# A change to a kernel

A Trainium2 kernel in Tile. Each change is traced through the code before it is run; then its result is given, and at the end why.

## The inputs

From the reference program:

~~~python
D_MODEL = 1024
BATCH = 1
SEQ = 256
DEPTH = 2
BLOCK = 128
EPS = 1e-6
NEG = -1e30
MLA_HEADS = 8
MLA_Q_RANK = 256
MLA_KV_RANK = 128
MLA_NOPE = 64
MLA_ROPE = 32
MLA_V = 64
MLA_WIDTH = MLA_HEADS * MLA_V
ROPE_THETA = 10000.0
SWA_HEADS = 8
SWA_KV_HEADS = 2
SWA_GROUP = SWA_HEADS // SWA_KV_HEADS
SWA_HEAD_DIM = 64
SWA_WINDOW = 128
SWA_WIDTH = SWA_HEADS * SWA_HEAD_DIM
SWA_KV_WIDTH = SWA_KV_HEADS * SWA_HEAD_DIM
DIFF_HEADS = 4
DIFF_HEAD_DIM = 64
DIFF_WIDTH = DIFF_HEADS * 2 * DIFF_HEAD_DIM
REL_BUCKETS = 32
REL_MAX_DIST = 128
REL_HEADS = SWA_HEADS + DIFF_HEADS
N_BRANCH = 3
IN_SPLITS = (MLA_Q_RANK, MLA_KV_RANK, MLA_ROPE, MLA_WIDTH,
             SWA_WIDTH, SWA_KV_WIDTH, SWA_KV_WIDTH, SWA_WIDTH,
             DIFF_WIDTH, DIFF_WIDTH, DIFF_WIDTH, DIFF_WIDTH,
             N_BRANCH * D_MODEL)
IN_COLS = sum(IN_SPLITS)
DEPTH_2 = 1
GRID_W = 64
CTX_LEN = 256
NA_HEAD_DIM = 64
N_NA_HEADS = (D_MODEL // 2) // NA_HEAD_DIM
NA_WIN_H = 8
NA_WIN_W = 16
def setup_inputs(seed=0):
    out = dict(first_inputs(seed))
    for name, value in second_inputs(seed + 1).items():
        if name != "x":
            out[name + "_2"] = value
    return out
def setup_inputs(seed=0):
    import zlib
    import numpy as np
    out = dict(_drawn_inputs(seed))
    spreads = {}
    factors = {'g_q': 2.696, 'sink': 8.0, 'g_post2_2': 4.34, 'na_rpb_2': 7.704}
    for name, (base, spread) in spreads.items():
        noise = np.random.default_rng([zlib.crc32(name.encode()), seed]).standard_normal(out[name].shape)
        drawn = base * np.exp(spread * noise) if base else spread * noise
        out[name] = jnp.asarray(drawn.astype(out[name].dtype))
    for name, factor in factors.items():
        out[name] = (out[name] * factor).astype(out[name].dtype)
    return out
~~~

## The kernel

This version passes the check below. Parts that the changes do not touch are left out, as marked.

~~~python
import math
from contextlib import ExitStack
import numpy as np
import concourse.bass as bass
import concourse.tile as tile
from concourse import mybir
from concourse._compat import with_exitstack
F32 = mybir.dt.float32
F32R = mybir.dt.float32r
U32 = mybir.dt.uint32
AF = mybir.ActivationFunctionType
ALU = mybir.AluOpType
AX = mybir.AxisListType
PSUM = bass.MemoryType.PSUM
P = 128
S = 256
D = 1024
KC = D // P
EPS = 1e-6
NEG = -1e30
HID = 2752
E = 16
CAP = 32
SL = 704
RAW = 1024
NRAW = 5
NSPL = 3
POOL_EVERY = 2
NL = 5
NW2 = 5
NW3 = 4
STAGE = None
def _fm(w, c0, n):
    return w[:, c0:c0 + n].reshape(-1, P, n).transpose(1, 0, 2).reshape(P, -1)
def _tm(w, k0, k1, c0, n):
    return w[k0 * P:k1 * P, c0:c0 + n].reshape(k1 - k0, P, n).transpose(1, 0, 2).reshape(P, -1)
def _tiles1(l, w_ada, w_in, w_uq, w_ukv, w_o, w_out):
    out = []
    def add(key, n, fn):
        out.append(((l,) + key, n, fn))
# ... lines 41 to 45 left out
    def uq(k):
        w = w_uq[l]
        r = w.reshape(256, 8, 96)[:, :, 64:96].reshape(256, 8, 2, 16)[:, :, ::-1].reshape(256, 256)
        return np.concatenate([w, r], axis=1)[k * P:(k + 1) * P]
# ... lines 50 to 52 left out
    def fm(name, c0, nt, perm=False):
        for i in range(nt):
            if perm:
                def mk(i=i):
                    w = w_in[l][:, c0:c0 + 512].reshape(D, 2, 4, 64).transpose(0, 2, 1, 3).reshape(D, 512)
                    return _fm(w, i * P, P)
            else:
                def mk(i=i):
                    return _fm(w_in[l], c0 + i * P, P)
            add((name, i), 1024, mk)
    def tm(name, c0):
        for h in range(4):
            add((name, h), 1024, lambda h=h: _tm(w_in[l], 2 * h, 2 * h + 2, c0, 512))
    fm("za", 416, 4)
    fm("qb", 928, 4, True)
    fm("kvb", 1440, 2)
    fm("zb", 1696, 4)
# ... lines 70 to 82 left out
FM2 = (("qn", 0), ("kn", 512), ("qh", 1536), ("zf", 2048), ("zb", 2560))
TM2 = (("vn", 1024), ("ih", 3072), ("gh", 3584))
def _tiles2(w_mod, w_in, w_out, w_router):
    out = []
    def add(key, n, fn):
        out.append((("m",) + key, n, fn))
# ... lines 89 to 102 left out
def _all_tiles(a=None):
    g = (lambda n: a[n]) if a is not None else (lambda n: None)
    t = []
    for l in range(2):
        t += _tiles1(l, g("w_ada"), g("w_in"), g("w_uq"), g("w_ukv"),
                     (g("w_o_mla"), g("w_o_swa"), g("w_o_diff")), g("w_out"))
    one = (lambda n: a[n][0]) if a is not None else (lambda n: None)
    t += _tiles2(one("w_mod_2"), one("w_in_2"), one("w_out_2"), one("w_router_2"))
    return t
def _offsets():
    off, o = {}, 0
    for key, n, _ in _all_tiles():
        off[key] = (o, n)
        o += n * P
    return off, o
def _pack_weights(a):
    off, tot = _offsets()
    flat = np.empty(tot, np.float32)
    for key, n, fn in _all_tiles(a):
        o, _ = off[key]
        flat[o:o + n * P] = np.ascontiguousarray(fn()).reshape(-1)
    return flat
WD_MAIN = 10 * 4 * 512
WD_ROW = WD_MAIN + 1536
# ... lines 127 to 141 left out
COLS = (("c", 8), ("c2", 8), ("cctx", 8), ("b_ada", 48), ("g_pre", 16), ("g_post", 16), ("g_q", 4), ("g_kv", 2),
        ("g_sub", 2), ("b_mod", 48), ("g_pre1", 8), ("g_post1", 8), ("g_pre2", 8), ("g_post2", 8), ("hgn", 1),
        ("lb", 8))
def _col_offsets():
    off, o = {}, 0
    for n, w in COLS:
        off[n] = (o, o + w)
        o += w
    return off, o
def _pack_cols(a):
    src = dict(c=a["c"], c2=a["c_2"], cctx=a["c_ctx_2"], b_ada=a["b_ada"], g_pre=a["g_pre"], g_post=a["g_post"],
               g_q=a["g_q"], g_kv=a["g_kv"], g_sub=a["g_sub"], b_mod=a["b_mod_2"], g_pre1=a["g_pre1_2"],
               g_post1=a["g_post1_2"], g_pre2=a["g_pre2_2"], g_post2=a["g_post2_2"], hgn=a["hg_norm_2"],
               lb=a["hg_lb_logits_2"])
    return np.ascontiguousarray(np.concatenate([np.asarray(src[n]).reshape(-1, P).T for n, _ in COLS], axis=1))
def _pack_rows(a):
    return np.ascontiguousarray(np.concatenate([np.asarray(a[n]).reshape(-1) for n in
                                                ("sink", "lam_q1", "lam_k1", "lam_q2", "lam_k2")])[None, :])
def _t5_bucket(rel):
    bounds = (1, 2, 3, 4, 5, 6, 7, 8, 12, 16, 23, 32, 46, 64, 91)
    n = np.abs(rel)
    return np.where(rel > 0, 16, 0) + np.searchsorted(np.array(bounds), n, side="right")
CST = (("ident", 128), ("tokid", 2))
# ... lines 165 to 167 left out
CSTS = (CST, CST1, CST2, CST3)
def _cst_offsets(cst=CST):
    off, o = {}, 0
    for n, w in cst:
        off[n] = (o, o + w)
        o += w
    return off, o
# ... lines 175 to 201 left out
    same = (p[:, None] // 32) == (p[None, :] // 32)
# ... lines 203 to 218 left out
    def __init__(self, hi, lo):
        self.hi, self.lo = hi, lo
    def __getitem__(self, i):
        return Op(self.hi[i], self.lo[i])
    def r(self, pat, **kw):
        return Op(self.hi.rearrange(pat, **kw), self.lo.rearrange(pat, **kw))
# ... lines 225 to 230 left out
)
LAYOUT2 = (
    (("f0", 512), ("f1", 512), ("qh", 512), ("kk0", 512), ("kk0", 512)),
    (("sp0", 1024), ("sp1", 1024), ("kpT0", 512)),
    (("kk1", 512), ("kk1", 512), ("qd0", 512), ("qd0", 512), ("d1s0", 512)),
    (("qd1", 512), ("qd1", 512), ("d1s1", 512), ("kp0", 512), ("kp1", 512)),
    (("ihx", 1024), ("am0", 512), ("am1", 512), ("kpT1", 512)),
)
class Carve:
    def __init__(self, big, pool, layout):
        self.big, self.pool, self.places, self.turn = big, pool, {}, {}
        for c, row in enumerate(layout):
            o = 0
            for tag, n in row:
                self.places.setdefault(tag, []).append((c, o, n))
                o += n
            assert o <= HID
    def tile(self, shape, dt, name=None, tag=None, bufs=None):
        if tag not in self.places:
            return self.pool.tile(shape, dt, name=name, tag=tag, bufs=bufs)
        k = self.turn.get(tag, 0)
        self.turn[tag] = k + 1
        c, o, n = self.places[tag][k % len(self.places[tag])]
        size = math.prod(shape[1:])
        assert size <= n and shape[0] == P
        v = self.big[c][:, o:o + size]
        if dt != F32:
            v = v.bitcast(dt)
        if len(shape) == 2:
            return v
        d = "abcd"[:len(shape) - 1]
        return v.rearrange("p (%s) -> p %s" % (" ".join(d), " ".join(d)), **dict(zip(d, shape[1:])))
@with_exitstack
def tile_kernel(ctx, tc, x_d, ctx_d, wf_d, wg_d, wu_d, wd_d, cols_d, rows_d, relb_d, rpb_d, cst_d, cst1_d, cst2_d, cst3_d, out_d):
    nc = tc.nc
    OFF, _ = _offsets()
    CO, ncol = _col_offsets()
    KO = {}
    for g in CSTS:
        KO.update(_cst_offsets(g)[0])
    persist = ctx.enter_context(tc.tile_pool(name="persist", bufs=1))
    small = ctx.enter_context(tc.tile_pool(name="small", bufs=4))
    mw1 = ctx.enter_context(tc.tile_pool(name="mw1", bufs=NL))
    t1 = ctx.enter_context(ExitStack())
    right = t1.enter_context(ExitStack())
    wr = right.enter_context(tc.tile_pool(name="wr", bufs=NRAW, side="right"))
    ws = right.enter_context(tc.tile_pool(name="ws", bufs=NSPL, side="right"))
    mid = right.enter_context(tc.tile_pool(name="mid", bufs=1, side="right"))
    left = t1.enter_context(ExitStack())
    wA = left.enter_context(tc.tile_pool(name="wA", bufs=1))
    pmm = ctx.enter_context(tc.tile_pool(name="pmm", bufs=3, space=PSUM))
    psc = ctx.enter_context(tc.tile_pool(name="psc", bufs=3, space=PSUM))
    ptp = ctx.enter_context(tc.tile_pool(name="ptp", bufs=2, space=PSUM))
    cols = persist.tile([P, ncol], F32, name="cols")
    nc.sync.dma_start(cols, cols_d)
    X = persist.tile([P, 2, D], F32, name="X")
    cst = persist.tile([P, P + 2], F32, name="cst")
    nc.sync.dma_start(cst, cst_d)
    ident = cst[:, 0:P]
    big = [mw1.tile([P, HID], F32, name="big%d" % i, tag="mw") for i in range(NL)]
    w1 = Carve(big, wA, LAYOUT1)
    cst1 = w1.tile([P, 640], F32, name="cst1", tag="cst1")
    def K(t, n):
        return t[:, KO[n][0]:KO[n][1]]
    def col(n, a=0, b=None):
        o0, o1 = CO[n]
        return cols[:, o0 + a:(o1 if b is None else o0 + b)]
    mhalf = persist.tile([P, 16], F32, name="mhalf")
    nc.vector.memset(mhalf, -0.5)
    ones = persist.tile([P, 1], F32, name="ones")
    nc.vector.memset(ones, 1.0)
    cnt = {"n": 0}
    def uid(s):
        cnt["n"] += 1
        return "%s_%d" % (s, cnt["n"])
    def st(n, nm="s", dt=F32, p=P):
        return small.tile([p, n], dt, name=uid(nm), tag="%s%d" % (nm, n))
    def dump(src):
        nc.sync.dma_start(out_d.rearrange("o (t p) d -> p (o t) d", p=P), src)
    def mm(ps, a, b, start, stop):
        nc.tensor.matmul(ps, a.hi, b.hi, start=start, stop=False)
        nc.tensor.matmul(ps, a.hi, b.lo, start=False, stop=False)
        nc.tensor.matmul(ps, a.lo, b.hi, start=False, stop=stop)
    def f32mm(ps, a, b, start=True, stop=True):
        nc.tensor.matmul(ps, a, b, start=start, stop=stop)
    def rstd(ss, n, scale=1.0, nm="rs"):
        w = ss.shape[1]
        v = st(w, nm)
        nc.vector.tensor_scalar(v, ss, scale / n, EPS, ALU.mult, ALU.add)
        nc.gpsimd.tensor_tensor(v, v, mhalf[:ss.shape[0], :w], ALU.pow)
        return v
    def ps_of(pool, tag):
        def f():
            return pool.tile([P, 512], F32, name=uid(tag), tag=tag)
        return f
    ps_mm, ps_sc, ps_tp = ps_of(pmm, "mm"), ps_of(psc, "sc"), ps_of(ptp, "tp")
    def load_raw(key):
        o, n = OFF[key]
        t = wr.tile([P, RAW], F32, name=uid("w"), tag="w")
        nc.sync.dma_start(t[:, :n], bass.AP(wf_d.tensor, wf_d.offset + o, [[n, P], [1, n]]))
        return t[:, :n]
    def split_to(dst, src):
        nc.scalar.copy(dst.hi, src)
        nc.vector.tensor_tensor(dst.lo, src, dst.hi.bitcast(F32), ALU.subtract)
    later = []
    def step():
        if later:
            if next(later[0], None) is None:
                later.pop(0)
                step()
    def W(key):
        cnt["w"] = cnt.get("w", 0) + 1
        if cnt["w"] % 2:
            step()
        t = load_raw(key)
        n = t.shape[1]
        hi = ws.tile([P, RAW], F32R, name=uid("wh"), tag="wh")[:, :n]
        lo = ws.tile([P, RAW], F32R, name=uid("wl"), tag="wl")[:, :n]
        nc.scalar.copy(hi, t)
        eng = nc.gpsimd if POOL_EVERY and cnt["w"] % POOL_EVERY == 0 else nc.vector
        eng.tensor_tensor(lo, t, hi.bitcast(F32), ALU.subtract)
        return Op(hi, lo)
    def fm_alloc(pool, tag, n, bufs=2):
        out = []
        for i in range(n // 4):
            hi = pool.tile([P, 4, S], F32R, name=uid(tag), tag=tag + "h", bufs=bufs)
            lo = pool.tile([P, 4, S], F32R, name=uid(tag), tag=tag + "l", bufs=bufs)
            out += [Op(hi[:, j], lo[:, j]) for j in range(4)]
        return out
    def silu_cols(src, n):
        th = st(n, "sc")
        nc.scalar.activation(th, src, AF.Tanh, scale=0.5)
        nc.vector.tensor_scalar(th, th, 1.0, 0.5, ALU.add, ALU.mult)
        r = persist.tile([P, n], F32, name=uid("silc"))
        nc.vector.tensor_tensor(r, th, src, ALU.mult)
        return r
# ... lines 367 to 369 left out
    def mod_group(keys, jobs):
        accs = [w1.tile([P, D], F32, name=uid("macc"), tag="macc", bufs=2) for _ in jobs]
        for k, key in enumerate(keys):
            yield True
            w = load_raw(key)
            for (c, _, _), acc in zip(jobs, accs):
                if k == 0:
                    nc.vector.tensor_scalar(acc, w, c[:, 0:1], None, ALU.mult)
                else:
                    nc.vector.scalar_tensor_tensor(acc, w, c[:, k:k + 1], acc, ALU.mult, ALU.add)
        for (_, out, bias), acc in zip(jobs, accs):
            tp = ps_tp()
            for i in range(8):
                f32mm(tp[:, i:i + 1], acc[:, i * P:(i + 1) * P], ones)
            nc.vector.tensor_tensor(out, tp[:, 0:8], bias, ALU.add)
    def bcast_row(src, dst):
        for hf in range(2):
            tp = ps_tp()
            for i in range(4):
                f32mm(tp[:, i * P:(i + 1) * P], src[:, 4 * hf + i:4 * hf + i + 1].to_broadcast([P, P]), ident)
            nc.vector.tensor_copy(dst[:, hf * 512:(hf + 1) * 512], tp)
    modv = [persist.tile([P, 24], F32, name="mod%d" % l) for l in range(2)]
    m2 = persist.tile([P, 48], F32, name="m2")
    mc = persist.tile([P, 16], F32, name="mc")
    def mods1(l, q):
        return mod_group([(l, "ada", q, k) for k in range(8)],
                  [(cact, modv[l][:, 8 * q:8 * q + 8], col("b_ada", 24 * l + 8 * q, 24 * l + 8 * q + 8))])
    def mods2(q):
        jobs = [(cact2, m2[:, 8 * q:8 * q + 8], col("b_mod", 8 * q, 8 * q + 8))]
        if q < 2:
            jobs.append((cactc, mc[:, 8 * q:8 * q + 8], col("b_mod", 8 * q, 8 * q + 8)))
        return mod_group([("m", "mod", q, k) for k in range(8)], jobs)
    def normalise(src, xn):
        ss = st(2, "ss")
        nc.scalar.activation(xn[:, 0], src[:, 0], AF.Square, accum_out=ss[:, 0:1])
        nc.vector.tensor_tensor_reduce(xn[:, 1], src[:, 1], src[:, 1], 1.0, 0.0, ALU.mult, ALU.add, accum_out=ss[:, 1:2])
        r = rstd(ss, D)
        nc.vector.tensor_scalar(xn[:, 0], src[:, 0], r[:, 0:1], None, ALU.mult)
        nc.scalar.mul(xn[:, 1], src[:, 1], r[:, 1:2])
    def transposed(xn, a, b, dst, pool):
        for i in range(0, KC, 2):
            tp = ps_tp()
            for j in range(2):
                for t in range(2):
                    nc.tensor.transpose(tp[:, j * S + t * P:j * S + (t + 1) * P], xn[:, t, (i + j) * P:(i + j + 1) * P],
                                        ident)
            for j in range(2):
                k = i + j
                s = tp[:, j * S:(j + 1) * S]
                f = pool.tile([P, S], F32, name=uid("h32"), tag="h32", bufs=2)
                nc.scalar.activation(dst[k].hi, s, AF.Identity, bias=b[:, k:k + 1], scale=a[:, k:k + 1])
                nc.vector.tensor_scalar(f, s, a[:, k:k + 1], b[:, k:k + 1], ALU.mult, ALU.add)
                nc.vector.tensor_tensor(dst[k].lo, f, dst[k].hi.bitcast(F32), ALU.subtract)
    def fm_proj(keys, hT, emit):
        for i in range(0, len(keys), 2):
            o = ps_mm()
            for j in range(2):
                w = W(keys[i + j]).r("p (k c) -> p k c", k=KC)
                for k in range(KC):
                    mm(o[:, j * S:(j + 1) * S], w[:, k], hT[k], k == 0, k == KC - 1)
            emit(i // 2, o.rearrange("p (j s) -> p j s", j=2))
    def tm_proj(keys, n, hT, emit):
        o = [ps_mm(), ps_mm()]
        for h, key in enumerate(keys):
            w = W(key).r("p (k c) -> p k c", k=2)
            for t in range(2):
                for k in range(2):
                    kk = 2 * h + k
                    mm(o[t][:, :n], hT[kk][:, t * P:(t + 1) * P], w[:, k], kk == 0, kk == KC - 1)
        for t in range(2):
            emit(t, o[t][:, :n])
    def ks(name, n, pre):
        return [pre + (name, i) for i in range(n)]
    def silu2(dst, ps):
        nc.scalar.activation(dst, ps, AF.Tanh, scale=0.5)
        nc.vector.scalar_tensor_tensor(dst, dst, 1.0, ps, ALU.add, ALU.mult)
    def finish():
        while later:
            step()
    nc.sync.dma_start(X, x_d.rearrange("o (t p) d -> p (o t) d", p=P))
    xn0 = wA.tile([P, 2, D], F32, name="xn0", tag="xn")
# ... lines 451 to 454 left out
    trow = nc.dram_tensor("rel_rows", [12, 512], F32, kind="Internal").ap()
    def rel_rows():
        relb = w1.tile([P, 12], F32, name="relb", tag="relb")
        nc.vector.memset(relb[32:33, 0:8], NEG)
        nc.vector.memset(relb[32:33, 8:12], 0.0)
        nc.sync.dma_start(relb[0:32], relb_d)
        onehot = w1.tile([P, 512], F32, name="onehot", tag="og")
        nc.sync.dma_start(onehot, cst1_d[:, 640:1152])
        tps = ps_tp()
        f32mm(tps[:12], relb[:33], onehot[:33])
        tsb = w1.tile([P, 512], F32, name="tsb", tag="rp")
        nc.vector.tensor_copy(tsb[:12], tps[:12])
        nc.sync.dma_start(trow, tsb[:12])
    def rel_tile(h):
        t = w1.tile([P, 384], F32, name=uid("rel"), tag="rel", bufs=2)
        nc.sync.dma_start(t, bass.AP(trow.tensor, trow.offset + h * 512, [[1, P], [1, 384]]))
        return t
    sink = persist.tile([P, 16], F32, name="sink")
    lam = persist.tile([P, 2], F32, name="lam")
    lam_init = [0.8 - 0.6 * math.exp(-0.3 * l) for l in range(2)]
    def lambdas():
        nc.sync.dma_start(sink, rows_d[:, 0:16].to_broadcast([P, 16]))
        rows = w1.tile([P, 512], F32, name="rows", tag="og")
# ... lines 478 to 490 left out
    def back(a):
        d = [list(x) for x in a.ap]
        return bass.AP(a.tensor, a.offset + (d[-1][1] - 1) * d[-1][0], d[:-1] + [[-d[-1][0], d[-1][1]]])
    def tiles_back(a):
        return back(a.rearrange("p j (t q) -> p (j t) q", t=2))
    def softmax_rows(sc, bias, sinkcol, half):
        mx = st(2, "mx")
        if bias is not None:
            for t in range(2):
                nc.vector.tensor_tensor_reduce(sc[:, t], sc[:, t], bias[:, (1 - t) * P:(1 - t) * P + S], 1.0, -3e38,
                                               ALU.add, ALU.max, accum_out=mx[:, t:t + 1])
        else:
# ... lines 503 to 509 left out
        p = w1.tile([P, 2, S], F32, name=uid("p"), tag="p", bufs=3)
        for t in range(2):
            nc.scalar.activation(p[:, t], sc[:, t], AF.Exp, bias=nm[:, t:t + 1], accum_out=sm[:, t:t + 1])
        if sinkcol is not None:
            es = st(2, "es")
            nc.scalar.activation(es, nm, AF.Exp, bias=sinkcol)
            nc.vector.tensor_tensor(sm, sm, es, ALU.add)
        r = st(2, "r")
# ... lines 518 to 521 left out
    def transpose_p(p, rev):
        tp = ps_tp()
        for kt in range(2):
            for t in range(2):
                nc.tensor.transpose(tp[:, kt * S + t * P:kt * S + (t + 1) * P], p[:, t, kt * P:(kt + 1) * P], ident)
        PT = w1.tile([P, 2, S], F32, name=uid("PT"), tag="PT", bufs=2)
        dst = PT.rearrange("p k (t q) -> p (k t) q", t=2)
        nc.scalar.copy(back(dst) if rev else dst, tp.rearrange("p (x q) -> p x q", x=4))
        return PT
    def layer1(l, xn, after_tok, before_out):
        L = (l,)
        md = modv[l]
        A = st(8, "modA")
        nc.vector.scalar_tensor_tensor(A, md[:, 8:16], 1.0, col("g_pre", 8 * l, 8 * l + 8), ALU.add, ALU.mult)
        B = md[:, 0:8]
        if xn is None:
            xn = w1.tile([P, 2, D], F32, name=uid("xn"), tag="xn")
# ... lines 539 to 541 left out
        cqT = w1.tile([P, 2, S], F32, name=uid("cqT"), tag="cqT")
        ckvT = w1.tile([P, S], F32, name=uid("ckvT"), tag="ckvT")
        ps_kr = ps_sc()
        def on_tok(t, ps):
            ss = st(2, "ss")
            u = w1.tile([P, 416], F32, name=uid("tok"), tag="tok", bufs=2)
# ... lines 548 to 559 left out
            nc.scalar.mul(u[:, 256:384], ps[:, 256:384], r[:, 1:2])
            tp = ps_tp()
            for i in range(3):
                nc.tensor.transpose(tp[:, i * P:(i + 1) * P], u[:, i * P:(i + 1) * P], ident)
# ... lines 564 to 570 left out
        def gate_fm(name):
            z = w1.tile([P, 4, S], F32, name=uid("z"), tag="z", bufs=2)
            def on(i, ps):
                silu2(z[:, 2 * i:2 * i + 2], ps)
            fm_proj(ks(name, 4, L), hT, on)
            return z
        za = gate_fm("za")
        qm = w1.tile([P, 8, S], F32, name=uid("qm"), tag="qm")[:96]
        km = w1.tile([P, 8, S], F32, name=uid("km"), tag="km")[:96]
        vm = w1.tile([P, 2, 512], F32, name=uid("vm"), tag="v", bufs=2)
# ... lines 581 to 586 left out
        for g in range(4):
# ... lines 588 to 597 left out
            tmp = w1.tile([P, 2, S], F32, name=uid("rp"), tag="rp")[:96]
# ... lines 599 to 613 left out
        def attend(pair, qk, bias, sinkcols, v_of, z, oT):
# ... lines 615 to 629 left out
            f = w1.tile([P, S], F32, name=uid("o32"), tag="o32", bufs=2)
# ... lines 631 to 636 left out
        y = w1.tile([P, KC, S], F32, name=uid("y"), tag="qm")
        def gate_cols(b, i):
            g = w1.tile([P, 2, S], F32, name=uid("g"), tag="g", bufs=4)
            def on(_, ps):
                nc.scalar.activation(g, ps, AF.Tanh, scale=0.5)
            fm_proj([L + ("g%d" % b, 2 * i + j) for j in range(2)], hT, on)
            return g
# ... lines 644 to 660 left out
        qb = w1.tile([P, 4, S], F32, name=uid("qb"), tag="q", bufs=2)
        kb = w1.tile([P, S], F32, name=uid("kb"), tag="kb")
        vb = w1.tile([P, 2, P], F32, name=uid("vb"), tag="vb")
        def on_qb(i, ps):
            nc.scalar.mul(tiles_back(qb[:, 2 * i:2 * i + 2]), ps.rearrange("p j (t q) -> p (j t) q", t=2), 0.125)
        fm_proj(ks("qb", 4, L), hT, on_qb)
        def on_kvb(i, ps):
            nc.scalar.copy(kb, ps[:, 0])
            u = w1.tile([P, S], F32, name=uid("vbT"), tag="vbT")
            nc.vector.tensor_copy(u, ps[:, 1])
            tp = ps_tp()
            for t in range(2):
                nc.tensor.transpose(tp[:, t * P:(t + 1) * P], u[:, t * P:(t + 1) * P], ident)
            nc.vector.tensor_copy(vb, tp[:, 0:S].rearrange("p (t c) -> p t c", t=2))
# ... lines 675 to 679 left out
            def qk(j, pr=pr):
                h = 2 * pr + j
                g = h // 4
                return qb[64 * g:64 * g + 64, h % 4], kb[64 * g:64 * g + 64]
# ... lines 684 to 687 left out
        qc = w1.tile([P, 4, S], F32, name=uid("qc"), tag="q", bufs=2)
        kz = w1.tile([P, 2, 4 * S], F32, name=uid("kz"), tag="km")
        kc = kz[:, 0].rearrange("p (k s) -> p k s", k=4)
        def on_qc(i, ps):
            nc.scalar.mul(tiles_back(qc[:, 2 * i:2 * i + 2]), ps.rearrange("p j (t q) -> p (j t) q", t=2), 0.125)
        fm_proj(ks("qc", 4, L), hT, on_qc)
        def on_kc(i, ps):
            nc.vector.tensor_copy(kc[:, 2 * i:2 * i + 2], ps)
        fm_proj(ks("kc", 4, L), hT, on_kc)
        vc = w1.tile([P, 2, 512], F32, name=uid("vc"), tag="v", bufs=2)
        def on_vc(t, ps):
            nc.vector.tensor_copy(vc[:, t], ps)
        tm_proj(ks("vc", 4, L), 512, hT, on_vc)
        zc = kz[:, 1].rearrange("p (t c) -> p t c", t=2)
        def on_zc(t, ps):
            silu2(zc[:, t], ps)
# ... lines 704 to 707 left out
        ocs = w1.tile([P, 2, 512], F32, name=uid("ocs"), tag="z", bufs=2)
        for h in range(4):
            bias = rel_tile(8 + h)
            scs = [ps_sc().rearrange("p (t s) -> p t s", t=2) for _ in range(2)]
            for t in range(2):
                for j in range(2):
                    f32mm(scs[j][:, t], qc[64 * j:64 * j + 64, h, t * P:(t + 1) * P], kc[64 * j:64 * j + 64, h])
            (p0, r0), (p1, r1) = [softmax_rows(scs[j], bias, None, False) for j in range(2)]
            nc.vector.tensor_scalar(r1, r1, lam[:, l:l + 1], None, ALU.mult)
            for t in range(2):
                nc.vector.tensor_scalar(p0[:, t], p0[:, t], r0[:, t:t + 1], None, ALU.mult)
                nc.vector.scalar_tensor_tensor(p0[:, t], p1[:, t], r1[:, t:t + 1], p0[:, t], ALU.mult, ALU.add)
            at = transpose_p(p0, True)
            po = ps_tp()
            for t in range(2):
                for kt in range(2):
# ... lines 724 to 726 left out
        for t in range(2):
            heads_out(ocs[:, t], zc[:, t], gsub, oTc, t, w1.tile([P, 512], F32, name=uid("og"), tag="og"))
# ... lines 729 to 732 left out
        gpb = w1.tile([P, D], F32, name=uid("gpb"), tag="gpb")
# ... lines 734 to 739 left out
    def heads_out(o, z, gcol, oT, t, og):
# ... lines 741 to 744 left out
        for h in range(4):
            nc.vector.scalar_tensor_tensor(og[:, h * P:(h + 1) * P], o[:, h * P:(h + 1) * P], r[:, h:h + 1],
                                           z[:, h * P:(h + 1) * P], ALU.mult, ALU.mult)
        tp = ps_tp()
        for h in range(4):
            nc.tensor.transpose(tp[:, h * P:(h + 1) * P], og[:, h * P:(h + 1) * P], ident)
# ... lines 751 to 755 left out
    def token_out(keys, aT, scl, gpb, pool, tag):
        ys = pool.tile([P, 2, D], F32, name=uid("ys"), tag=tag)
        ss = st(4, "ss")
        for n in range(2):
            def on(t, ps, n=n):
                nc.scalar.activation(ys[:, t, n * 512:(n + 1) * 512], ps, AF.Square, scale=scl,
                                     accum_out=ss[:, 2 * t + n:2 * t + n + 1])
                nc.vector.tensor_tensor(ys[:, t, n * 512:(n + 1) * 512], ps, gpb[:, n * 512:(n + 1) * 512], ALU.mult)
# ... lines 764 to 772 left out
    knc = mid.tile([P, 4, S], F32, name="knc")
    vnc = mid.tile([P, 2, 512], F32, name="vnc")
    S0 = [mid.tile([P, 4, P], F32, name="S0_%d" % d) for d in range(2)]
    zeros = mid.tile([P, S], F32, name="zeros")
    lbv = persist.tile([P, 4], F32, name="lbv")
    omlb = persist.tile([P, 4], F32, name="omlb")
    A1 = persist.tile([P, 8], F32, name="A1")
    Ac = persist.tile([P, 8], F32, name="Ac")
    A2 = persist.tile([P, 8], F32, name="A2")
# ... lines 782 to 795 left out
    def forget(keys, i, hT, kk, f):
        def on(_, o):
            nc.scalar.activation(f, o, AF.Sigmoid)
            nc.scalar.activation(kk, o, AF.Sigmoid, scale=-1.0)
            for j in range(2):
                h = 2 * i + j
                nc.vector.tensor_scalar(f[:, j], f[:, j], omlb[:, h:h + 1], lbv[:, h:h + 1], ALU.mult, ALU.add)
                nc.gpsimd.tensor_scalar(kk[:, j], kk[:, j], omlb[:, h:h + 1], None, ALU.mult)
        fm_proj(keys, hT, on)
    def scan(out, f, rev):
        return (back(out), back(f)) if rev else (out, f)
    C = ("m",)
    def ctx_norm(pool, xtag, jtag, jb, ttag, tpool):
        cx = pool.tile([P, 2, D], F32, name=uid("cx"), tag=xtag)
        nc.sync.dma_start(cx, ctx_d.rearrange("o (t p) d -> p (o t) d", p=P))
        cj = pool.tile([P, D], F32, name=uid("cj"), tag=jtag, bufs=jb)
# ... lines 812 to 821 left out
    def ctx_first():
        nc.vector.scalar_tensor_tensor(Ac, mc[:, 8:16], 1.0, col("g_pre1"), ALU.add, ALU.mult)
        hc["T"] = ctx_norm(w1, "km", "macc", 2, "oT", w1)
    def ctx_keys():
        hcT = hc["T"]
        def on_knc(i, ps):
            nc.scalar.copy(knc[:, 2 * i:2 * i + 2], ps)
        fm_proj(ks("kn", 4, C), hcT, on_knc)
        def on_vnc(t, ps):
            nc.scalar.copy(vnc[:, t], ps)
        tm_proj(ks("vn", 4, C), 512, hcT, on_vnc)
    def ctx_values(hcT):
        ihc = wA.tile([P, 2, 512], F32, name="ihc", tag="q", bufs=2)
        def on_ihc(t, ps):
            nc.scalar.copy(ihc[:, t], ps)
        tm_proj(ks("ih", 4, C), 512, hcT, on_ihc)
        return ihc
    def ctx_gates(hcT, d, i):
        fk = wA.tile([P, 2, 2, S], F32, name=uid("fk"), tag="z", bufs=2)
        gk = wA.tile([P, 2, 2, S], F32, name=uid("gk"), tag="v", bufs=2)
        f, kk, g = fk[:, 0], fk[:, 1], gk[:, 0]
        forget([C + ("zb" if d else "zf", 2 * i + j) for j in range(2)], i, hcT, kk, f)
        for j in range(2):
            if d == 0:
                nc.vector.memset(g[:, j, S - 1:S], 1.0)
                o, q = scan(g[:, j, 0:S - 1], f[:, j, 1:S], True)
            else:
                nc.vector.memset(g[:, j, 0:1], 1.0)
                o, q = scan(g[:, j, 1:S], f[:, j, 0:S - 1], False)
            nc.vector.tensor_tensor_scan(o, q, zeros[:, 0:S - 1], 1.0, ALU.mult, ALU.add)
        nc.gpsimd.tensor_tensor(kk, kk, g, ALU.mult)
        return kk, gk[:, 1]
    def ctx_state(ihc, d, i, G):
        kk, kt = G
        tp = ps_tp()
        for j in range(2):
            for t in range(2):
                nc.tensor.transpose(tp[:, j * S + t * P:j * S + (t + 1) * P], kk[:, j, t * P:(t + 1) * P], ident)
        nc.vector.tensor_copy(kt, tp.rearrange("p (j s) -> p j s", j=2))
        so = ps_tp()
        for j in range(2):
            h = 2 * i + j
            for t in range(2):
                f32mm(so[:, j * P:(j + 1) * P], kt[:, j, t * P:(t + 1) * P], ihc[:, t, h * P:(h + 1) * P], t == 0, t == 1)
        nc.vector.tensor_copy(S0[d][:, 2 * i:2 * i + 2], so[:, 0:2 * P].rearrange("p (h v) -> p h v", h=2))
    def biases():
        rel_rows()
        lambdas()
# ... lines 870 to 880 left out
    G1 = persist.tile([P, 8], F32, name="G1")
    G2 = persist.tile([P, 8], F32, name="G2")
    nc.vector.scalar_tensor_tensor(A1, m2[:, 8:16], 1.0, col("g_pre1"), ALU.add, ALU.mult)
    nc.vector.scalar_tensor_tensor(A2, m2[:, 32:40], 1.0, col("g_pre2"), ALU.add, ALU.mult)
    nc.vector.tensor_tensor(G1, m2[:, 16:24], col("g_post1"), ALU.mult)
    nc.vector.tensor_tensor(G2, m2[:, 40:48], col("g_post2"), ALU.mult)
    ba = Carve(big, wA, LAYOUT2)
    ihx = ba.tile([P, 2, 4, P], F32, tag="ihx")
    amat = [ba.tile([P, 2, S], F32, tag="am%d" % d) for d in range(2)]
    d1s = [ba.tile([P, 2, S], F32, tag="d1s%d" % d) for d in range(2)]
    def hg_tiles():
        return [[ba.tile([P, 2, S], F32, tag="%s%d" % (n, d)) for n in ("f", "kk", "qd", "kp")] for d in range(2)]
    def ch(a):
        return a.rearrange("p h (n c) -> p (h n) c", c=32)
    def hg_gates(i, T):
        qh = ba.tile([P, 2, S], F32, tag="qh")
        def on_qh(_, ps):
            nc.scalar.copy(qh, ps)
        fm_proj([C + ("qh", 2 * i + j) for j in range(2)], hT, on_qh)
        res = []
        for d, nm in enumerate(("zf", "zb")):
# ... lines 902 to 905 left out
            fe = ch(f)[:, :, edge:edge + 1]
            nc.gpsimd.tensor_copy(ch(d1s[d])[:, :, edge:edge + 1], fe)
            nc.gpsimd.memset(fe, 0.0)
            for j in range(2):
                o, q = scan(f[:, j], f[:, j], d == 1)
                _, q1 = scan(f[:, j], d1s[d][:, j], d == 1)
                nc.vector.tensor_tensor_scan(o, q, q1, 0.0, ALU.mult, ALU.add)
            ebe = st(16, "ebe")
            nc.vector.tensor_copy(ebe.unsqueeze(2), ch(f)[:, :, fin:fin + 1])
            nc.gpsimd.tensor_tensor(qd, qh, f, ALU.mult)
            for j in range(2):
                nc.vector.reciprocal(kp[:, j], f[:, j])
            nc.vector.tensor_tensor(kk, kk, kp, ALU.mult)
            nc.gpsimd.tensor_tensor(ch(kp), ch(kk), ebe.unsqueeze(2).to_broadcast([P, 16, 32]), ALU.mult)
            res.append((kk, qd, kp, ebe))
        return res
    def hg_within(R):
        kpTs = []
        for d in range(2):
            kk, qd, kp, _ = R[d]
            pa = ps_sc()
            for j in range(2):
                for t in range(2):
                    f32mm(pa[:, j * S + t * P:j * S + (t + 1) * P], kk[:, j, t * P:(t + 1) * P], qd[:, j, t * P:(t + 1) * P])
            nc.vector.copy_predicated(amat[d].rearrange("p h (t c) -> p (h t) c", t=2),
                                      masks[d].unsqueeze(1).to_broadcast([P, 4, P]), pa.rearrange("p (x c) -> p x c", x=4))
            kpT = ba.tile([P, 2, 2, P], F32, tag="kpT%d" % d)
            tp = ps_tp()
            for j in range(2):
                for t in range(2):
                    nc.tensor.transpose(tp[:, j * S + t * P:j * S + (t + 1) * P], kp[:, j, t * P:(t + 1) * P], ident)
            nc.scalar.copy(kpT, tp.rearrange("p (j t c) -> p j t c", j=2, t=2))
            kpTs.append(kpT)
        return kpTs
    def hg_states(h, R, kpTs):
        j = h % 2
        for c in range(4):
            nc.gpsimd.tensor_copy(ihx[32 * c:32 * c + 32, :, c, :], ih[32 * c:32 * c + 32, :, h * P:(h + 1) * P])
        sps = spx if j else [ba.tile([P, 8, P], F32, tag="sp%d" % d) for d in range(2)]
        for d in range(2):
            ebe, sp = R[d][3], sps[d]
            order = list(range(8)) if d == 0 else list(range(7, -1, -1))
            nc.scalar.copy(sp[:, order[0]], S0[d][:, h])
            for t in ((0, 1) if d == 0 else (1, 0)):
                pk = ps_sc()
                f32mm(pk, kpTs[d][:, j, t], ihx[:, t].rearrange("p c v -> p (c v)"))
                for n in order:
                    if n // 4 != t or n == order[7]:
                        continue
                    nx = order[order.index(n) + 1]
                    nc.vector.scalar_tensor_tensor(sp[:, nx], sp[:, n], ebe[:, 8 * j + n:8 * j + n + 1],
                                                   pk[:, (n % 4) * P:(n % 4 + 1) * P], ALU.mult, ALU.add)
        return sps
    def hg_out(h, R, sps):
        j = h % 2
        po = ps_tp()
        for t in range(2):
            ov = po[:, t * P:(t + 1) * P]
            for d in range(2):
                nc.tensor.matmul(ov, amat[d][:, j, t * P:(t + 1) * P], ih[:, t, h * P:(h + 1) * P], start=d == 0,
                                 stop=False, skip_group_check=True)
            for d in range(2):
                for c in range(4):
                    nc.tensor.matmul(ov[32 * c:32 * c + 32], R[d][1][:, j, t * P + 32 * c:t * P + 32 * c + 32],
                                     sps[d][:, 4 * t + c], start=False, stop=d == 1, skip_group_check=True)
        nc.scalar.copy(oh[:, :, h * P:(h + 1) * P], po[:, 0:S].rearrange("p (t c) -> p t c", t=2))
    lower_bounds()
    hcT = ctx_norm(wA, "km", "q", 2, "oT", wA)
    ihc = ctx_values(hcT)
    units = [(d, i) for d in range(2) for i in range(2)]
    G = []
    for n, u in enumerate(units):
        G.append(ctx_gates(hcT, *u))
        if n:
            ctx_state(ihc, *units[n - 1], G[n - 1])
    for v in d1s + amat + [ihx]:
        nc.gpsimd.memset(v, 0.0)
    xn = wA.tile([P, 2, D], F32, name="xn2", tag="xn")
    normalise(X, xn)
    hT = fm_alloc(wA, "hT", KC)
    transposed(xn, A1, B1, hT, wA)
    ohgh = wA.tile([P, 2, 2, 512], F32, name="ohgh", tag="km")
    oh, gh = ohgh[:, 0], ohgh[:, 1]
    def rotate(dst, src):
        pr = ps_mm()
        f32mm(pr, K(cst2, "rot"), src.rearrange("p j s -> p (j s)"))
        pr = pr.rearrange("p (j s) -> p j s", j=2)
        cs = K(cst2, "acos").unsqueeze(1).to_broadcast([P, 2, S])
        sn = K(cst2, "asin").unsqueeze(1).to_broadcast([P, 2, S])
        tmp = wA.tile([P, 2, S], F32, name=uid("rt"), tag="gpb")
        nc.vector.tensor_tensor(tmp, pr, sn, ALU.mult)
        nc.gpsimd.tensor_tensor(src, src, cs, ALU.mult)
        nc.gpsimd.tensor_tensor(dst, src.rearrange("p j (t q) -> p (j t) q", t=2),
                                tmp.rearrange("p j (t q) -> p (j t) q", t=2), ALU.add)
    def on_kn(i, ps):
        u = wA.tile([P, 2, S], F32, name=uid("ku"), tag="PT", bufs=2)
        nc.scalar.copy(u, ps)
        rotate(kr[:, 2 * i:2 * i + 2].rearrange("p j (t q) -> p (j t) q", t=2), u)
    def on_qn(i, ps):
        u = wA.tile([P, 2, S], F32, name=uid("qu"), tag="PT", bufs=2)
        nc.vector.tensor_scalar(u, ps, 0.125, None, ALU.mult)
        nc.scalar.mul(tiles_back(qn[:, 2 * i:2 * i + 2]), ps.rearrange("p j (t q) -> p (j t) q", t=2), 0.125)
        rotate(tiles_back(qr[:, 2 * i:2 * i + 2]), u)
    def on_vn(t, ps):
        nc.scalar.copy(vn[:, t], ps)
    def on_gh(t, ps):
        nc.scalar.activation(gh[:, t], ps, AF.Tanh, scale=0.5)
        nc.gpsimd.tensor_scalar(gh[:, t], gh[:, t], 1.0, None, ALU.add)
    R0 = hg_gates(0, hg_tiles())
    ctx_state(ihc, *units[3], G[3])
    ih = wA.tile([P, 2, 512], F32, name="ih", tag="q", bufs=2)
    def on_ih(t, ps):
        nc.scalar.copy(ih[:, t], ps)
    tm_proj(ks("ih", 4, C), 512, hT, on_ih)
    cst2 = wA.tile([P, 960], F32, name="cst2", tag="v", bufs=2)
    nc.sync.dma_start(cst2, cst2_d)
# ... lines 1022 to 1024 left out
    spxx = wA.tile([P, 2, 8, P], F32, name="spx", tag="xn")
    spx = [spxx[:, d] for d in range(2)]
    kr = wA.tile([P, 4, S], F32, name="kr", tag="v", bufs=2)
# ... lines 1028 to 1031 left out
    qn = wA.tile([P, 4, S], F32, name="qn", tag="z", bufs=2)
    qr = wA.tile([P, 4, S], F32, name="qr", tag="z", bufs=2)
# ... lines 1034 to 1037 left out
    vn = wA.tile([P, 2, 512], F32, name="vn", tag="q", bufs=2)
# ... lines 1039 to 1046 left out
    og = wA.tile([P, 2, 512], F32, name="og2", tag="xn")
    for t in range(2):
        heads_out(oh[:, t], gh[:, t], hgn, mixT[4:8], t, og[:, t])
    gpb = wA.tile([P, D], F32, name="gpb2", tag="gpb")
    bcast_row(G1, gpb)
    oacc = {}
    def out_part(n, h, first=False, last=False):
        w = W(C + ("wout", n, h)).r("p (k c) -> p k c", k=2)
        if first:
            oacc[n, 0] = ps_mm()
            oacc[n, 1] = ps_sc() if n else ps_mm()
        for t in range(2):
            for k in range(2):
                mm(oacc[n, t], mixT[2 * h + k][:, t * P:(t + 1) * P], w[:, k], first and k == 0, last and k == 1)
    for n in range(0 if STAGE == "mix" else 2):
        out_part(n, 2, first=True)
        out_part(n, 3)
    def na_scores(pr, j, t, rp):
        lo = 64 * j
        p = wA.tile([P, 512], F32, name=uid("pn"), tag="PT", bufs=2)
        sc = ps_sc()
        f32mm(sc[:, 0:S], qr[lo:lo + 64, pr, t * P:(t + 1) * P], kr[lo:lo + 64, pr])
        f32mm(sc[:, S:2 * S], qn[lo:lo + 64, pr, t * P:(t + 1) * P], knc[lo:lo + 64, pr])
# ... lines 1070 to 1074 left out
        nc.vector.tensor_scalar(m1, mx[:, 0:1], mx[:, 1:2], -1.0, ALU.max, ALU.mult)
        nc.scalar.activation(p, sc, AF.Exp, bias=m1, accum_out=sm)
        r = st(1, "r")
        nc.vector.reciprocal(r, sm)
        nc.vector.tensor_scalar(p, p, r, None, ALU.mult)
        return p
    def na_back(p, t, PT):
        tp = ps_tp()
        for kt in range(4):
            nc.tensor.transpose(tp[:, kt * P:(kt + 1) * P], p[:, kt * P:(kt + 1) * P], ident)
        nc.scalar.copy(back(PT[:, :, t * P:(t + 1) * P]), tp.rearrange("p (x q) -> p x q", x=4))
    def na_values(pr, PTs):
        ps = ps_tp()
        for kt in range(4):
            for j in range(2):
                h = 2 * pr + j
                v = (vn if kt < 2 else vnc)[:, kt % 2, 64 * h:64 * h + 64]
                f32mm(ps[64 * j:64 * j + 64, 0:S], v, PTs[j][:, kt], kt == 0, kt == 3)
        split_to(mixT[pr], ps[:, 0:S])
    todo = []
    for pr in range(4):
        PTs = []
        rp = wA.tile([P, 2, 2, 4, 64], F32, name=uid("rpb"), tag="hTl", bufs=2)
        for j in range(2):
            for t in range(2):
                for r in range(2):
                    nc.sync.dma_start(rp[64 * r:64 * r + 64, j, t],
                                      bass.AP(rpb_d.tensor, rpb_d.offset + (2 * pr + j) * 465 + (6 - 2 * t + r) * 31 + 15 - 63,
                                              [[1, 64], [31, 4], [1, 64]]))
            nc.gpsimd.tensor_tensor(rp[:, j], rp[:, j],
                                    K(cst2, "namask").unsqueeze(1).unsqueeze(1).to_broadcast([P, 2, 4, 64]), ALU.add)
            PT = wA.tile([P, 4, S], F32, name=uid("PTn"), tag="hTh", bufs=2)
# ... lines 1107 to 1115 left out
    if STAGE == "mix":
        yy = wA.tile([P, 8, S], F32, name="yy", tag="xn")
# ... lines 1118 to 1123 left out
    ys = wA.tile([P, 2, 2, 512], F32, name="ys", tag="xn")
    XT = wA.tile([P, 2, KC, P], F32, name="XT", tag="km")
    r2 = []
    for t in range(2):
# ... lines 1128 to 1134 left out
        for n in range(2):
            xv = X[:, t, n * 512:(n + 1) * 512]
            nc.vector.scalar_tensor_tensor(xv, ys[:, t, n], r, xv, ALU.mult, ALU.add)
            tp = ps_tp()
            for k in range(4):
                nc.tensor.transpose(tp[:, k * P:(k + 1) * P], xv[:, k * P:(k + 1) * P], ident)
# ... lines 1141 to 1146 left out
    wrt = wA.tile([P, KC, E], F32, name="wrt", tag="h32", bufs=2)
    o, n = OFF[C + ("rt",)]
    nc.sync.dma_start(wrt, bass.AP(wf_d.tensor, wf_d.offset + o, [[n, P], [E, KC], [1, E]]))
    blkc = wA.tile([E, 512], F32, name="blkc", tag="v", bufs=2)
    nc.sync.dma_start(blkc, cst3_d[:E, KO["blk"][0]:KO["blk"][1]])
    wra = wA.tile([P, KC, E], F32, name="wra", tag="h32", bufs=2)
    nc.vector.tensor_tensor(wra, wrt, A2.unsqueeze(2).to_broadcast([P, KC, E]), ALU.mult)
    pb = ps_tp()
    for k in range(KC):
        f32mm(pb[:, 0:E], B2[:, k:k + 1].to_broadcast([P, P]), wrt[:, k], k == 0, k == KC - 1)
    rb = st(E, "rb")
    nc.vector.tensor_copy(rb, pb[:, 0:E])
    affT = wA.tile([E, S], F32, name="affT", tag="z", bufs=2)
# ... lines 1160 to 1167 left out
        nc.scalar.activation(af, af, AF.Exp, bias=mx, accum_out=sm)
        nc.vector.reciprocal(sm, sm)
        nc.vector.tensor_scalar(af, af, sm, None, ALU.mult)
        tp = ps_tp()
        nc.tensor.transpose(tp[:E, 0:P], af, ident)
        nc.vector.tensor_copy(affT[:, t * P:(t + 1) * P], tp[:E, 0:P])
    top = wA.tile([E, 4, CAP], F32, name="top", tag="z", bufs=2)
# ... lines 1175 to 1182 left out
    blk = wA.tile([E, E, CAP], F32, name="blkidx", tag="PT", bufs=2)
# ... lines 1184 to 1190 left out
    sel = persist.tile([P, 2, E], F32, name="sel")
    for i, src in enumerate((idxf, vals)):
        rep = wA.tile([E, 4, CAP], F32, name=uid("rep"), tag="q", bufs=2)
# ... lines 1194 to 1199 left out
    mw2 = ctx.enter_context(tc.tile_pool(name="mw2", bufs=NW2, side="right", reuse_waits="tile"))
    mw3 = ctx.enter_context(tc.tile_pool(name="mw3", bufs=NW3, reuse_waits="tile"))
    me = ctx.enter_context(tc.tile_pool(name="me", bufs=1, reuse_waits="tile"))
    iota = me.tile([P, S], F32, name="iota")
    nc.sync.dma_start(iota, cst3_d[:, KO["iota"][0]:KO["iota"][1]])
    oneh = me.tile([P, 2, E * CAP], F32, name="oneh")
    def gather(g):
# ... lines 1207 to 1210 left out
        xs = me.tile([P, KC, P], F32, name=uid("xsT"), tag="xsT", bufs=2)
# ... lines 1212 to 1224 left out
    acc = me.tile([P, 2, D], F32, name="acc")
    z64 = me.tile([P, 64], F32, name="z64")
    nc.vector.memset(z64, 0.0)
    ns = [0]
    def slot():
        i = ns[0]
        ns[0] += 1
        if i < NL:
            return big[i]
        i %= NL + NW2 + NW3
        p = mw1 if i < NL else mw2 if i < NL + NW2 else mw3
        return p.tile([P, HID], F32, name=uid("mw"), tag="mw")
    def bank(pool, tag):
        return pool.tile([P, 512], F32, name=uid(tag), tag=tag)
    xs = gather(0)
    gpb2 = me.tile([P, D], F32, name="gpb3")
    for e in range(E):
# ... lines 1242 to 1256 left out
        hid = me.tile([P, 2, 352], F32, name=uid("hid"), tag="hid")
# ... lines 1258 to 1267 left out
        hT = me.tile([P, 6, P], F32, name=uid("hidT"), tag="hidT")
# ... lines 1269 to 1295 left out
        yd = me.tile([P, 2, 512], F32, name=uid("yd"), tag="yd")
        nc.scalar.copy(yd[:, 0], pd[0])
        nc.vector.tensor_copy(yd[:, 1], pd[1])
        pt = me.tile([P, S], F32, name=uid("pt"), tag="pt", bufs=2)
# ... lines 1300 to 1309 left out
    fj = me.tile([P, 2, 512], F32, name="fj", tag="yd")
# ... lines 1311 to 1340 left out
def kernel(**inputs):
    import concourse.bacc as _bacc
    from concourse.bass_utils import run_bass_kernel_spmd as _run
    arrays = host_arrays({k: np.asarray(v) for k, v in inputs.items()})
    nc = _bacc.Bacc("TRN2", target_bir_lowering=False, num_devices=1)
    args = [nc.dram_tensor(n, a.shape, mybir.dt.from_np(a.dtype), kind="ExternalInput").ap() for n, a in arrays.items()]
    args.append(nc.dram_tensor("out_0_dram", (1, S, D), F32, kind="ExternalOutput").ap())
    with tile.TileContext(nc) as tc:
        tile_kernel(tc, *args)
    r = _run(nc, [arrays], core_ids=[0])
    return r.results[0]["out_0_dram"]
~~~

## The check

Each version is built for the chip and then run in the instruction-level simulator with its race detector on. The run must end, and the outputs must be finite and agree with the reference within bounds. A version can fail by a data race, a semaphore race, a deadlock, NaN or inf, wrong values, a read of memory that it has not written, or a refusal by the build. The simulator fills memory that was never written with NaN and refuses most reads of bytes that still belong to an earlier tile. Tile gives a tile its slot at its first write; tiles of one tag take their slots in the order in which the code first writes them, while other ready work may be reordered; a deadlock over slots is found when the kernel is built.

## Change 1, to the kernel above

~~~diff
--- before.py
+++ after.py
@@ -29,6 +29,9 @@
 NL = 5
 NW2 = 5
 NW3 = 4
+MODN = 2
+STEPN = 3
+STEPD = 4
 STAGE = None
 def _fm(w, c0, n):
     return w[:, c0:c0 + n].reshape(-1, P, n).transpose(1, 0, 2).reshape(P, -1)
@@ -234,7 +237,7 @@
     (("sp0", 1024), ("sp1", 1024), ("kpT0", 512)),
     (("kk1", 512), ("kk1", 512), ("qd0", 512), ("qd0", 512), ("d1s0", 512)),
     (("qd1", 512), ("qd1", 512), ("d1s1", 512), ("kp0", 512), ("kp1", 512)),
-    (("ihx", 1024), ("am0", 512), ("am1", 512), ("kpT1", 512)),
+    (("kp0", 512), ("kp1", 512), ("am0", 512), ("am1", 512), ("kpT1", 512)),
 )
 class Carve:
     def __init__(self, big, pool, layout):
@@ -340,7 +343,7 @@
                 step()
     def W(key):
         cnt["w"] = cnt.get("w", 0) + 1
-        if cnt["w"] % 2:
+        if cnt["w"] % STEPD < STEPN:
             step()
         t = load_raw(key)
         n = t.shape[1]
@@ -378,10 +381,13 @@
                 else:
                     nc.vector.scalar_tensor_tensor(acc, w, c[:, k:k + 1], acc, ALU.mult, ALU.add)
         for (_, out, bias), acc in zip(jobs, accs):
-            tp = ps_tp()
-            for i in range(8):
-                f32mm(tp[:, i:i + 1], acc[:, i * P:(i + 1) * P], ones)
-            nc.vector.tensor_tensor(out, tp[:, 0:8], bias, ALU.add)
+            for i in range(0, 8, MODN):
+                if MODN < 8:
+                    yield True
+                tp = ps_tp()
+                for j in range(i, i + MODN):
+                    f32mm(tp[:, j - i:j - i + 1], acc[:, j * P:(j + 1) * P], ones)
+                nc.vector.tensor_tensor(out[:, i:i + MODN], tp[:, 0:MODN], bias[:, i:i + MODN], ALU.add)
     def bcast_row(src, dst):
         for hf in range(2):
             tp = ps_tp()
@@ -885,7 +891,6 @@
     nc.vector.tensor_tensor(G1, m2[:, 16:24], col("g_post1"), ALU.mult)
     nc.vector.tensor_tensor(G2, m2[:, 40:48], col("g_post2"), ALU.mult)
     ba = Carve(big, wA, LAYOUT2)
-    ihx = ba.tile([P, 2, 4, P], F32, tag="ihx")
     amat = [ba.tile([P, 2, S], F32, tag="am%d" % d) for d in range(2)]
     d1s = [ba.tile([P, 2, S], F32, tag="d1s%d" % d) for d in range(2)]
     def hg_tiles():
@@ -939,22 +944,21 @@
         return kpTs
     def hg_states(h, R, kpTs):
         j = h % 2
-        for c in range(4):
-            nc.gpsimd.tensor_copy(ihx[32 * c:32 * c + 32, :, c, :], ih[32 * c:32 * c + 32, :, h * P:(h + 1) * P])
         sps = spx if j else [ba.tile([P, 8, P], F32, tag="sp%d" % d) for d in range(2)]
+        pk = [ps_sc(), ps_sc(), ps_sc(), ps_tp()]
+        for d in range(2):
+            for t in ((0, 1) if d == 0 else (1, 0)):
+                q = (2 * d + t) * P
+                for c in range(4):
+                    f32mm(pk[c][:, q:q + P], kpTs[d][32 * c:32 * c + 32, j, t], ih[32 * c:32 * c + 32, t, h * P:(h + 1) * P])
         for d in range(2):
             ebe, sp = R[d][3], sps[d]
             order = list(range(8)) if d == 0 else list(range(7, -1, -1))
             nc.scalar.copy(sp[:, order[0]], S0[d][:, h])
-            for t in ((0, 1) if d == 0 else (1, 0)):
-                pk = ps_sc()
-                f32mm(pk, kpTs[d][:, j, t], ihx[:, t].rearrange("p c v -> p (c v)"))
-                for n in order:
-                    if n // 4 != t or n == order[7]:
-                        continue
-                    nx = order[order.index(n) + 1]
-                    nc.vector.scalar_tensor_tensor(sp[:, nx], sp[:, n], ebe[:, 8 * j + n:8 * j + n + 1],
-                                                   pk[:, (n % 4) * P:(n % 4 + 1) * P], ALU.mult, ALU.add)
+            for n, nx in zip(order, order[1:]):
+                q = (2 * d + n // 4) * P
+                nc.vector.scalar_tensor_tensor(sp[:, nx], sp[:, n], ebe[:, 8 * j + n:8 * j + n + 1], pk[n % 4][:, q:q + P],
+                                               ALU.mult, ALU.add)
         return sps
     def hg_out(h, R, sps):
         j = h % 2
@@ -978,7 +982,7 @@
         G.append(ctx_gates(hcT, *u))
         if n:
             ctx_state(ihc, *units[n - 1], G[n - 1])
-    for v in d1s + amat + [ihx]:
+    for v in d1s + amat:
         nc.gpsimd.memset(v, 0.0)
     xn = wA.tile([P, 2, D], F32, name="xn2", tag="xn")
     normalise(X, xn)
~~~

### Trace

1. The hunks, in order.
- Constants: `MODN = 2`, `STEPN = 3`, `STEPD = 4` are added.
- `LAYOUT2` row 4: `ihx` (1024 columns of `big[4]`) gives way to second places for `kp0` and `kp1`.
- `W`: `step()` runs on 3 of 4 calls instead of 1 of 2. This touches `later` and the tag `w`.
- `mod_group` tail: four trips, each with a `yield`, a fresh `tp` tile (`ptp`, 2 slots), two matmuls and one add on `out[:, i:i+2]`.
- The `ihx` allocation is removed.
- `hg_states`: the GpSimd copies go. `pk` becomes three `sc` tiles (`psc`, 3 slots) and one `tp` tile, written by 16 matmuls with K=32. The recurrence is re-indexed.
- The memset list loses `ihx`.

2. Layout. Row 4 holds 512·5 = 2560 ≤ `HID` = 2752, so the assert holds. `kp0` has places (3, 1536) and (4, 0). `kp1` has (3, 2048) and (4, 512). The first `hg_tiles()` call takes row 3 and the second takes row 4. `am0` stays at 1024, `am1` at 1536 and `kpT1` at 2048. Are the new places read unwritten now that the memset is gone? `nc.vector.reciprocal(kp[:, j], f[:, j])` for j = 0, 1 covers all 512 columns before `tensor_tensor(kk, kk, kp, ...)` reads them. These are views of the tile `big[4]`, so Tile tracks them against earlier users of those columns.

3. The `mod_group` tail. Trip i=0 writes `tp[:, 0:1]` from `acc[:, 0:128]` and `tp[:, 1:2]` from `acc[:, 128:256]`, then adds `bias[:, 0:2]` into `out[:, 0:2]`. Trip i=4 uses j = 4, 5. Trip i=6 uses j = 6, 7, which is `acc[:, 768:1024]`, into `out[:, 6:8]`. Each matmul has start and stop true. The second one clears bits, not data, so column 0 survives. Each `tp` is made, written and read between two yields, so no `tp` slot is held across foreign code.

4. `step` and `W`. Every yield gives `True`, so `next(later[0], None) is None` holds only at exhaustion. A one-job group now has 8 + 4 = 12 yields, and a two-job group has 8 + 8 = 16. Taken 3 per 4 calls, 12 yields need 16 calls of `W`, the same as 8 yields at 1 per 2. The two-job group needs about 21 calls instead of 16. Does a reader of `modv`, `m2` or `mc` now come before the last add? The lines that fill `later`, drain groups and call `finish()` (451–454, 564–570, 729–739, 870–880) are left out and decide this. The same lines decide whether `ctx_norm(w1, "km", "macc", 2, ...)` meets live `macc` accumulators. The printed `finish()` loops until `later` is empty, whatever the yield count. This point stays open.

5. Neighbours of the new `tp` use. `step()` runs inside `W`, which `fm_proj`, `tm_proj` and `out_part` call while holding `mm` tiles. The printed `tp` users (among them `on_kvb`, `transpose_p`, `ctx_state`, `bcast_row`) call no `W` between `ps_tp()` and its read, so no printed path needs a third live `tp`.

6. The new matmuls: shapes. `kpTs[d]` is [P, 2, 2, P], written whole by `nc.scalar.copy(kpT, tp.rearrange(...))`, with token on the partition. `kpTs[d][32c:32c+32, j, t]` is [32, 128] and `ih[32c:32c+32, t, hP:(h+1)P]` is [32, 128]. Both start at partition 32c, which is 0, 32, 64 or 96. The output is [128, 128] at PSUM partition 0. The Trainium skill, "TensorE: Matmul & The Clock Gate", states that the row position follows where both operands start, at 0, 32, 64 or 96, and the column position follows the output. It reports a measured four-row-tile K=32 packing. Its remark on a fault in quadrant 3 concerns a column group of the bus table, and here c=3 selects a row group. The operands are SBUF fp32 and the output is PSUM fp32. `ih` is written by `on_ih` for both t before line 1022.

7. Bank conflict. The Trainium skill, "PSUM — Partial Sum Buffer", warns that two TensorE writes from different row tiles into one bank collide. The inner loop issues c = 0, 1, 2, 3 into `pk[0]`, `pk[1]`, `pk[2]`, `pk[3]`. These are four tiles live together, each [P, 512] fp32 = 2 KiB, so four banks. Each bank receives four writes, all from row tile c:
- (d=0, t=0): q=0
- (d=0, t=1): q=128
- (d=1, t=1): q=384
- (d=1, t=0): q=256

What of an earlier tile in the same slot, written from another row tile? The slot is freed only after that tile's reader finishes, and the reader waited for its matmuls. The same holds for the next tile in the slot. The line `pk = [ps_sc(), ps_sc(), ps_sc(), ps_tp()]` closes the suspicion. VectorE reading q=0 while TensorE writes q=128 of the same tile is a same-bank pair of two engines, which Tile serialises.

8. Written-bits. All 16 matmuls have `start=True, stop=True` on disjoint columns, and nothing accumulates. Each start clears bits only, so all 512 columns hold fresh data.

9. Values. The old `ihx[:, t]` was block-diagonal, so column block c of `pk` was the sum over tokens 32c..32c+31 of tile t. The new `pk[c][:, q:q+P]` is the same sum without the zero rows. The recurrence runs as follows:
- d=0, n=0: nx=1, q=0, `pk[0]`.
- d=0, n=5: nx=6, q=128, `pk[1]`.
- d=0, n=6 (last): nx=7, `pk[2]` at 128.
- d=1, n=7: nx=6, q=(2+1)·128=384, `pk[3]`.
- d=1, n=1 (last): nx=0, q=256, `pk[1]`.

Each q equals (2d+t)·P with t = n//4. `order[7]` is skipped as before. The `ebe` index `8*j+n` is unchanged.

10. Slots. `hg_states` needs all 3 `sc` slots and 1 of 2 `tp` slots at once. Is any `sc` tile live across it? `pa` in `hg_within` is consumed by `copy_predicated`. `oacc[1, 1] = ps_sc()` comes after `heads_out` reads `oh`, so after every `hg_out`. `ps_kr` belongs to layer 1. The calls are in left-out lines 1022–1046. In any call order each printed function releases its PSUM tiles before it returns. Is `pk[0]` released when part is never read (q=256 serves n=0 of d=1, which is skipped)? Release depends on the accessors, and every `pk[c]` has readers. Those readers need `S0`, `ebe` and a `sp` buffer, whose earlier readers in `hg_out` precede the call in code. `hg_out` can use the second `tp` slot. The printed lines show no cycle.

11. Removed work. The GpSimd copies ordered `ih` before the matmul through `ihx`. The matmul now reads `ih` directly and Tile tracks that read. No printed line still names `ihx`. SBUF and PSUM pool sizes are unchanged.

12. Weighing. No fault is certain on the printed lines. The riskiest new access is the set of concurrent row-tile matmuls into PSUM, closed by the four separate tiles in `pk = [...]`. The remaining risks, in order, are the changed pacing of `later` against unseen readers (step 4), a refusal of the operands at partition 96 (step 6), and slot pressure on `sc` (step 10). The forecast is that the version passes.

Verdict before the run: it passes the check (chance of passing: 62 in 100).

### Result

The version passed the check.

## Why change 1 passed

A near version failed with a data race:

~~~text
PsumBankConflict: PSUM bank conflict (core 0): PE WRITE(sc_1608_8377) and the earlier PE WRITE(sc_1608_8377) both use PSUM bank 5, partitions 0-31, and nothing orders them: the earlier instruction is PE instruction #4714 and engine PE is only synchronized with PE instructions through #4641. PSUM collision: two Tensor Engine matmuls from different row tiles (stationary operands at SBUF partitions 0 and 64, tiling mode 32x128) write the same PSUM bank quadrant (partitions 0-127 and 0-127) without ordering. The PE array runs different row tiles of one tiling mode concurrently; on trn2 this is NRT error 1004 (PSUM_COLLISION) at 4 or more fp32 columns per matmul and silently wrong sums at 1-2 col [cut]
~~~

From that version to this one:

~~~diff
--- before.py
+++ after.py
@@ -946,18 +946,18 @@
         j = h % 2
         sps = spx if j else [ba.tile([P, 8, P], F32, tag="sp%d" % d) for d in range(2)]
+        pk = [ps_sc(), ps_sc(), ps_sc(), ps_tp()]
+        for d in range(2):
+            for t in ((0, 1) if d == 0 else (1, 0)):
+                q = (2 * d + t) * P
+                for c in range(4):
+                    f32mm(pk[c][:, q:q + P], kpTs[d][32 * c:32 * c + 32, j, t], ih[32 * c:32 * c + 32, t, h * P:(h + 1) * P])
         for d in range(2):
             ebe, sp = R[d][3], sps[d]
             order = list(range(8)) if d == 0 else list(range(7, -1, -1))
             nc.scalar.copy(sp[:, order[0]], S0[d][:, h])
-            pk = [ps_sc(), ps_sc()]
-            for t in ((0, 1) if d == 0 else (1, 0)):
-                for c in range(4):
-                    q = 2 * t + c // 2
-                    f32mm(pk[c % 2][:, q * P:(q + 1) * P], kpTs[d][32 * c:32 * c + 32, j, t],
-                          ih[32 * c:32 * c + 32, t, h * P:(h + 1) * P])
             for n, nx in zip(order, order[1:]):
-                q = n // 2
-                nc.vector.scalar_tensor_tensor(sp[:, nx], sp[:, n], ebe[:, 8 * j + n:8 * j + n + 1],
-                                               pk[n % 2][:, q * P:(q + 1) * P], ALU.mult, ALU.add)
+                q = (2 * d + n // 4) * P
+                nc.vector.scalar_tensor_tensor(sp[:, nx], sp[:, n], ebe[:, 8 * j + n:8 * j + n + 1], pk[n % 4][:, q:q + P],
+                                               ALU.mult, ALU.add)
         return sps
     def hg_out(h, R, sps):
~~~

The exposed place is the K=32 matmul loop in `hg_states`. `kpTs[d][32 * c:32 * c + 32, j, t]` starts at partition 0, 32, 64 or 96, so each `c` is a different row tile.

The deciding rule stands in the Trainium skill, "PSUM — Partial Sum Buffer": different row tiles must not write one PSUM bank at the same time, and software has to keep them apart. The message states the same rule.

The near version had `pk = [ps_sc(), ps_sc()]` and wrote `pk[c % 2]`. There `c` = 0 and `c` = 2 both write `pk[0]`, and `c` = 1 and `c` = 3 both write `pk[1]`. The message names two PE writes to `sc_1608_8377` in bank 5, with stationary operands at partitions 0 and 64. That matches `c` = 0 and `c` = 2, so the tile is likely `pk[0]`. Their columns were disjoint, which does not help, because both cover partitions 0-127 of one bank.

The passing version has `pk = [ps_sc(), ps_sc(), ps_sc(), ps_tp()]` and writes `pk[c][:, q:q + P]`. Four live 2 KiB tiles take four banks. Each bank receives four writes, at `q` = 0, 128, 384 and 256, all from one row tile. The reads `pk[n % 4][:, q:q + P]` with `q = (2 * d + n // 4) * P` match these writes. On a chip: not run.

The trace in hindsight. Step 7 decided it: one PSUM tile per row tile, the line that the near version lacks. Step 9's indices recount correctly.

Step 10 has one false claim: "each printed function releases its PSUM tiles before it returns". `out_part` keeps `oacc[n, 0]` and `oacc[n, 1]` past its return. This does no harm, since it is traced after `heads_out`.

Step 4 rested on left-out lines and stayed open. Step 10 rested on left-out call sites, and so did step 2's claim about the second `hg_tiles()` call. The pass settles three doubts for the build and the simulator: the pacing of `later`, the operands at partition 96 and the use of all three `sc` slots.

To carry over. When a K=128 matmul is split into K=32 matmuls whose operands start at partitions 0, 32, 64 and 96, map each start partition to its PSUM tile and check that no bank quadrant is written by two row tiles without ordering. Disjoint columns in one bank do not separate them.
